# A change to a kernel

A Trainium2 kernel in Tile. Each change is traced through the code before it is run; then its result is given, and at the end why.

## The inputs

From the reference program:

~~~python
D_MODEL = 1024
BATCH = 1
SEQ = 1024
DEPTH = 2
N_AB_LAYERS = (DEPTH + 1) // 2
N_C_LAYERS = DEPTH // 2
RG_WIDTH = D_MODEL
RG_BLOCKS = 8
RG_BLOCK_DIM = RG_WIDTH // RG_BLOCKS
RG_CONV = 4
RG_C = 8.0
HG_WIDTH = D_MODEL
HG_HEAD_DIM = 128
HG_HEADS = HG_WIDTH // HG_HEAD_DIM
HG_CHUNK = 64
AB_IN_WIDTH = 2 * RG_WIDTH + 4 * HG_WIDTH
AB_MIX_WIDTH = RG_WIDTH + HG_WIDTH
AB_SPLITS = [RG_WIDTH, 2 * RG_WIDTH, 2 * RG_WIDTH + HG_WIDTH,
             2 * RG_WIDTH + 2 * HG_WIDTH, 2 * RG_WIDTH + 3 * HG_WIDTH]
RW_WIDTH = 2 * D_MODEL
RW_HEAD_DIM = 64
RW_HEADS = RW_WIDTH // RW_HEAD_DIM
RW_LORA = 64
RMS_EPS = 1e-6
GN_EPS = 64e-5
kernel_name = "hybrid_rglru_hgrn2_rwkv7_trunk"
_first_inputs = setup_inputs
_narrow_inputs = setup_inputs
~~~

The reference program's inputs, by name, type and shape:

~~~text
x: float32 [1, 1024, 1024]
ab_norm_g: float32 [1, 1024]
ab_w_in: float32 [1, 1024, 6144]
rg_conv_w: float32 [1, 4, 1024]
rg_conv_b: float32 [1, 1024]
rg_w_a: float32 [1, 8, 128, 128]
rg_b_a: float32 [1, 1024]
rg_w_x: float32 [1, 8, 128, 128]
rg_b_x: float32 [1, 1024]
rg_lambda: float32 [1, 1024]
hg_lb_logits: float32 [2, 1024]
hg_norm_g: float32 [1, 128]
ab_w_out: float32 [1, 2048, 1024]
c_norm_g: float32 [1, 1024]
c_mu: float32 [1, 6, 1024]
c_w_r: float32 [1, 1024, 2048]
c_w_k: float32 [1, 1024, 2048]
c_w_v: float32 [1, 1024, 2048]
c_w_g: float32 [1, 1024, 2048]
c_w0: float32 [1, 2048]
c_w1: float32 [1, 1024, 64]
c_w2: float32 [1, 64, 2048]
c_a0: float32 [1, 2048]
c_a1: float32 [1, 1024, 64]
c_a2: float32 [1, 64, 2048]
c_k_k: float32 [1, 2048]
c_k_a: float32 [1, 2048]
c_r_k: float32 [1, 32, 64]
c_lnx_g: float32 [1, 2048]
c_lnx_b: float32 [1, 2048]
c_w_o: float32 [1, 2048, 1024]
final_g: float32 [1024]
~~~

## The kernel

This version passes the check below. Parts that the changes do not touch are left out, as marked.

~~~python
import math
from contextlib import ExitStack
import concourse.bass as bass
import concourse.tile as tile
from concourse import mybir
from concourse.masks import make_identity
from concourse._compat import with_exitstack
F32 = mybir.dt.float32
F32R = mybir.dt.float32r
U32 = mybir.dt.uint32
AF = mybir.ActivationFunctionType
ALU = mybir.AluOpType
AX = mybir.AxisListType
PSUM = bass.MemoryType.PSUM
DRAM = bass.MemoryType.DRAM
P = 128
T = 1024
D = 1024
TH = 512
NK = D // P
NCH = TH // 64
NPAIR = 16
KAPPA = math.exp(-0.5)
@with_exitstack
def trunk_kernel(ctx: ExitStack, tc: tile.TileContext, I, out, dbg=None):
    nc = tc.nc
    V, S, G, PE = nc.vector, nc.scalar, nc.gpsimd, nc.tensor
    mult, add, sub = ALU.mult, ALU.add, ALU.subtract
    cp = ctx.enter_context(tc.tile_pool(name="cp", bufs=1))
    big = ctx.enter_context(tc.tile_pool(name="big", bufs=16))
    wp = ctx.enter_context(tc.tile_pool(name="wp", bufs=3))
    pp = ctx.enter_context(tc.tile_pool(name="pp", bufs=1, space=PSUM))
    dp = ctx.enter_context(tc.tile_pool(name="dp", bufs=1, space=DRAM))
    def pg(name):
        return pp.tile([P, 512], F32, tag="g", bufs=2, name=name)
    def pm(name):
        return pp.tile([P, 512], F32, tag="m", bufs=2, name=name)
    def pe_(name):
        return pp.tile([P, 512], F32, tag="e", bufs=1, name=name)
    def pq_(name):
        return pp.tile([P, 512], F32, tag="q", bufs=1, name=name)
    def ph_(name):
        return pp.tile([P, 512], F32, tag="h", bufs=1, name=name)
    def py_(name):
        return pp.tile([P, 512], F32, tag="y", bufs=1, name=name)
    def after(later, earlier):
        tc.add_manual_dep(later.ins, earlier.ins.name,
                          mybir.DependencyInfo(mybir.DependencyClass.NoSync, mybir.DependencyReason.DATA),
                          reason="order of activation tables")
    setup = ExitStack()
    tp = setup.enter_context(tc.tile_pool(name="tp", bufs=1))
    ident = cp.tile([P, P], F32, name="ident")
    make_identity(nc, ident)
    onesr = cp.tile([P, P], F32R, name="onesr")
    bdr = cp.tile([P, P], F32R, name="bdr")
    triu = cp.tile([P, P], F32, name="triu")
    rwm = cp.tile([P, P], F32, name="rwm")
    cols = cp.tile([P, 4], F32, name="cols")
# ... lines 59 to 62 left out
    sm64 = cp.tile([P, TH], F32, name="sm64")
# ... lines 64 to 67 left out
    strict = tp.tile([P, P], F32, name="strict")
# ... lines 69 to 75 left out
    tmpc = tp.tile([P, P], F32, name="tmpc")
# ... lines 77 to 80 left out
    cent = cp.tile([P, P], F32, name="cent")
    V.scalar_tensor_tensor(cent, tmpc, -1.0 / 64, ident, op0=mult, op1=add)
    groups = [
        [("ab_norm_g", 8), ("rg_conv_w", 32), ("rg_conv_b", 8), ("rg_b_a", 8), ("rg_b_x", 8),
# ... lines 85 to 89 left out
    for gi, grp in enumerate(groups):
        n = sum(r for _, r in grp)
        rows = tp.tile([P, P], F32, name=f"rows{gi}")
        r0 = 0
        for name, r in grp:
# ... lines 95 to 103 left out
            r0 += r
        ps = pm(f"prm_ps{gi}")
        PE.transpose(ps[:, :n], rows[:n, :], ident[:n, :n])
        pt = cp.tile([P, P], F32, name=f"prm{gi}")
        V.tensor_copy(pt[:, :n], ps[:, :n])
        r0 = 0
        for name, r in grp:
            prm[name] = pt[:, r0:r0 + r]
            r0 += r
    setup.close()
    lam = prm["rg_lambda"]
    small = cp.tile([P, 12, 8], F32, name="small")
    e_, y_, y2, hh, sp8, spn8, q0, q1, lb, omlb, q2, q3 = (small[:, i, :] for i in range(12))
    S.activation(e_, lam, AF.Abs)
    S.activation(e_, e_, AF.Exp, scale=-1.0)
    V.tensor_scalar(y_, e_, 2.0, None, op0=add)
    V.reciprocal(y_, y_)
    V.tensor_tensor(y_, y_, e_, op=mult)
    V.tensor_tensor(y2, y_, y_, op=mult)
    V.tensor_scalar(hh, y2, 1.0 / 17, 1.0 / 15, op0=mult, op1=add)
    for c in (13, 11, 9, 7, 5, 3, 1):
        V.tensor_tensor(hh, hh, y2, op=mult)
        V.tensor_scalar(hh, hh, 1.0 / c, None, op0=add)
    V.tensor_tensor(hh, hh, y_, op=mult)
    V.tensor_scalar(q0, lam, -1.0, 0.0, op0=mult, op1=ALU.max)
    V.scalar_tensor_tensor(q0, hh, 2.0, q0, op0=mult, op1=add)
    V.tensor_scalar(sp8, q0, 8.0, None, op0=mult)
# ... lines 131 to 137 left out
    V.tensor_tensor(q3, q3, q2, op=add)
    V.reciprocal(q3, q3)
    V.tensor_tensor(lb, q2, q3, op=mult)
    V.tensor_scalar(omlb, lb, -1.0, 1.0, op0=mult, op1=add)
    eye = cp.tile([P, 8, 32], F32, name="eye")
# ... lines 143 to 146 left out
    kam1 = cp.tile([P, 16], F32, name="kam1")
    V.tensor_scalar(kam1, prm["c_k_a"], -1.0, 1.0, op0=mult, op1=add)
    y0d = dp.tile([16, P, T], F32, name="y0d")
    h1d = dp.tile([T, D], F32, name="h1d")
    u1d = dp.tile([2, P, NK, TH], F32, name="u1d")
    rd = dp.tile([2, NPAIR, P, TH], F32, name="rd")
    gd = dp.tile([2, NPAIR, P, TH], F32, name="gd")
    y1d = dp.tile([16, P, T], F32, name="y1d")
    lod = dp.tile([2, 2, P, TH], F32, name="lod")
    def load_w(src, k, c, name):
        k2 = k // 2
        v = src.rearrange("(k p) c -> p k c", p=P)
        hs, ls = [], []
        for q in range(2):
            ks = slice(q * k2, (q + 1) * k2)
            st = wp.tile([P, k2, c], F32, tag="wst", bufs=2, name=f"wst_{name}")
            nc.sync.dma_start(st, v[:, ks])
            h, l = wsplit(st, k2, c, name)
            hs += [h[:, i] for i in range(k2)]
            ls += [l[:, i] for i in range(k2)]
        return hs, ls
    def wsplit(st, k2, c, name):
        h = wp.tile([P, k2, c], F32R, tag="wH", bufs=3, name=f"wH_{name}")
        l = wp.tile([P, k2, c], F32R, tag="wL", bufs=3, name=f"wL_{name}")
        G.tensor_scalar(h, st, 1.0, None, op0=mult)
        V.tensor_tensor(l, st, h.bitcast(F32), op=sub)
        return h, l
    def xtiles(name):
        return ([big.tile([P, TH], F32R, tag="xH", name=f"{name}H{k}") for k in range(NK)],
                [big.tile([P, TH], F32R, tag="xL", name=f"{name}L{k}") for k in range(NK)])
    def gemm(ps, w, xh, xl):
        h, l = w
        for k in range(NK):
            PE.matmul(ps, h[k], xh[k], start=(k == 0), stop=False)
            PE.matmul(ps, h[k], xl[k], start=False, stop=False)
            PE.matmul(ps, l[k], xh[k], start=False, stop=(k == NK - 1))
    def rms_rstd(pool, ss, n, width, name):
        v = pool.tile([P, n], F32, tag="rs_v", bufs=2, name=f"rsv_{name}")
        r = pool.tile([P, n], F32, tag="rs_r", bufs=2, name=f"rsr_{name}")
        t = pool.tile([P, n], F32, tag="rs_t", bufs=2, name=f"rst_{name}")
        V.tensor_scalar(v, ss, 1.0 / width, 1e-6, op0=mult, op1=add)
        S.activation(r, v, AF.Sqrt)
        V.reciprocal(r, r)
        V.tensor_tensor(t, r, r, op=mult)
        V.tensor_tensor(t, t, v, op=mult)
        V.tensor_scalar(t, t, -0.5, 1.5, op0=mult, op1=add)
        V.tensor_tensor(r, r, t, op=mult)
        return r
    def split(pool, x, shape, tag, name, bufs=2):
        h = pool.tile(shape, F32R, tag=tag + "h", bufs=bufs, name=f"{name}_h")
        l = pool.tile(shape, F32R, tag=tag + "l", bufs=bufs, name=f"{name}_l")
        S.copy(h, x)
        G.tensor_tensor(l, x, h.bitcast(F32), op=sub)
        return h, l
    def out_proj(hf, yd, W, finish):
        yH, yL = [], []
        for g in range(2):
            yh, yl = xtiles("y")
            yH += yh
            yL += yl
        for q in range(16):
            st = wp.tile([P, TH], F32, tag="wst", bufs=2, name="yst")
            nc.scalar.dma_start(st, yd[q, :, hf * TH:(hf + 1) * TH])
            S.copy(yH[q], st)
            V.tensor_tensor(yL[q], st, yH[q].bitcast(F32), op=sub)
        for dq in range(4):
            acc = [pg(f"acc{i}") for i in range(2)]
            for kp in range(4):
                wh, wl = load_w(W[kp * 512:(kp + 1) * 512, dq * 256:(dq + 1) * 256], 4, 256, "o")
                for j in range(4):
                    kt = kp * 4 + j
# ... lines 218 to 228 left out
    with tc.tile_pool(name="pre", bufs=1) as pre:
        for hf in range(2):
            ss = pre.tile([P, 4], F32, tag="ss", bufs=2, name=f"ss{hf}")
            xts = []
            for tb in range(4):
                xt = pre.tile([P, D], F32, tag="xt", bufs=6, name=f"xt{tb}")
                r0 = hf * TH + tb * P
                (nc.sync if tb % 2 else nc.scalar).dma_start(xt, x2[r0:r0 + P, :])
                jk = pre.tile([P, D], F32, tag="jk", bufs=2, name="jk")
# ... lines 238 to 254 left out
    w0 = l0.enter_context(tc.tile_pool(name="w0", bufs=1))
    def W0(tag, name=None, bufs=1, shape=(P, TH), dtype=F32):
        return w0.tile(list(shape), dtype, tag=tag, bufs=bufs, name=name or tag)
# ... lines 258 to 265 left out
    def wblock(c0, name):
        return load_w(Win[:, c0:c0 + P], NK, P, name)
# ... lines 268 to 276 left out
        for hf in range(2):
# ... lines 278 to 293 left out
        for hf in range(2):
# ... lines 295 to 327 left out
        for hf in range(2):
# ... lines 329 to 352 left out
        for hf in range(2):
# ... lines 354 to 357 left out
        wv = wblock(4096 + n * P, "v")
        vts = []
        for hf in range(2):
# ... lines 361 to 372 left out
        for hf in range(2):
# ... lines 374 to 431 left out
    with tc.tile_pool(name="e0", bufs=1) as e0:
        for hf in range(2):
            ht = e0.tile([P, 4, D], F32, tag="ht", bufs=1, name=f"ht{hf}")
            for tb in range(4):
                r0 = hf * TH + tb * P
                nc.scalar.dma_start(ht[:, tb, :], x2[r0:r0 + P, :])
            def fin0(tb, cs, acc):
                V.tensor_tensor(ht[:, tb, cs], acc, ht[:, tb, cs], op=add)
            out_proj(hf, y0d, I["ab_w_out"][0], fin0)
            ss = e0.tile([P, 4], F32, tag="ss", bufs=2, name=f"ss1{hf}")
            for tb in range(4):
                r0 = hf * TH + tb * P
                nc.sync.dma_start(h1d[r0:r0 + P, :], ht[:, tb, :])
                jk = e0.tile([P, D], F32, tag="jk", bufs=2, name="jk")
# ... lines 446 to 448 left out
            for tb in range(4):
                hh_ = e0.tile([P, D], F32, tag="hs", bufs=4, name=f"hs{tb}")
                V.tensor_scalar(hh_, ht[:, tb, :], rstd[:, tb:tb + 1], None, op0=mult)
                hs.append(hh_)
            for k in range(NK):
# ... lines 454 to 456 left out
                uk = e0.tile([P, TH], F32, tag="uk", bufs=3, name="uk")
                S.activation(uk, ps, AF.Copy, scale=prm["c_norm_g"][:, k:k + 1])
                nc.sync.dma_start(u1d[hf, :, k, :], uk)
    if dbg is not None and "h1" in dbg:
        nc.sync.dma_start(dbg["h1"], h1d)
        return
    sper = cp.tile([P, NPAIR, 64], F32, name="sper")
    def shifted(pool, hf, k, tu="u", td="dl"):
        u = pool.tile([P, TH + 1], F32, tag=tu, bufs=2 if tu == "u" else 1, name="u")
        nc.sync.dma_start(u[:, 1:], u1d[hf, :, k, :])
        if hf == 0:
            G.memset(u[:, 0:1], 0.0)
        else:
            nc.sync.dma_start(u[:, 0:1], u1d[0, :, k, TH - 1:TH])
        dl = pool.tile([P, TH], F32, tag=td, bufs=1, name="dl")
        G.tensor_tensor(dl, u[:, 0:TH], u[:, 1:TH + 1], op=sub)
        return u[:, 1:TH + 1], dl
    def mix(x, u, dl, i, k, xh, xl):
        V.scalar_tensor_tensor(x, dl, prm["c_mu"][:, i * 8 + k:i * 8 + k + 1], u, op0=mult, op1=add)
        S.copy(xh, x)
        G.tensor_tensor(xl, x, xh.bitcast(F32), op=sub)
    with tc.tile_pool(name="gr", bufs=1) as gr:
        ws = []
        for w1 in ("c_w1", "c_a1"):
            hs, ls = [], []
            v = I[w1][0].rearrange("(k p) c -> p k c", p=P)
            for q in range(2):
                st = wp.tile([P, 4, P], F32, tag="wst", bufs=2, name="l1st")
                for d in range(2):
                    nc.sync.dma_start(st[:, :, d * 64:(d + 1) * 64], v[:, q * 4:q * 4 + 4])
                h = gr.tile([P, 4, P], F32R, name=f"{w1}h{q}")
                l = gr.tile([P, 4, P], F32R, name=f"{w1}l{q}")
                S.copy(h, st)
                V.tensor_tensor(l, st, h.bitcast(F32), op=sub)
                hs += [h[:, i] for i in range(4)]
                ls += [l[:, i] for i in range(4)]
            ws.append((hs, ls))
        for hf in range(2):
            pss = [pm("lora"), pm("lora")]
            for k in range(NK):
                u, dl = shifted(gr, hf, k)
                for j, i in ((0, 1), (1, 4)):
                    xh = gr.tile([P, TH], F32R, tag="lxh", bufs=2, name="lxh")
                    xl = gr.tile([P, TH], F32R, tag="lxl", bufs=2, name="lxl")
                    mix(gr.tile([P, TH], F32, tag="xm", bufs=2, name="xm"), u, dl, i, k, xh, xl)
                    h, l = ws[j]
                    PE.matmul(pss[j], h[k], xh, start=(k == 0), stop=False)
                    PE.matmul(pss[j], h[k], xl, start=False, stop=False)
                    PE.matmul(pss[j], l[k], xh, start=False, stop=(k == NK - 1))
            for j, act in ((0, AF.Tanh), (1, AF.Copy)):
                f = gr.tile([P, TH], F32, tag="lf", bufs=2, name="lf")
                S.activation(f, pss[j], act)
                nc.sync.dma_start(lod[hf, j], f)
        for i, nm, W in ((5, "g", I["c_w_g"][0]), (0, "r", I["c_w_r"][0])):
            xs = []
            for hf in range(2):
                xh, xl = xtiles(nm)
                for k in range(NK):
                    u, dl = shifted(gr, hf, k)
                    x = gr.tile([P, TH], F32, tag="xm", bufs=2, name="xm")
                    mix(x, u, dl, i, k, xh[k], xl[k])
                xs.append((xh, xl))
            for p in range(NPAIR):
                w = load_w(W[:, p * P:(p + 1) * P], NK, P, nm)
                for hf in range(2):
                    ps = pg("gr")
                    gemm(ps, w, *xs[hf])
                    o = gr.tile([P, TH], F32, tag="gro", bufs=3, name="gro")
                    if nm == "g":
                        lact = S.activation(o, ps, AF.Sigmoid)
                        V.tensor_tensor(o, ps, o, op=mult)
                        nc.scalar.dma_start(gd[hf, p], o)
                    else:
                        S.copy(o, ps)
                        nc.scalar.dma_start(rd[hf, p], o)
    hr = (slice(0, 64), slice(64, 128))
    ur = (slice(64, 128), slice(0, 64))
    identr = cp.tile([P, P], F32R, name="identr")
    V.tensor_copy(identr, ident)
    id2r = cp.tile([P, 64], F32R, name="id2r")
    for h in range(2):
        V.tensor_copy(id2r[hr[h]], ident[hr[h], hr[h]])
    cw0n = cp.tile([P, 16], F32, name="cw0n")
    ca0n = cp.tile([P, 16], F32, name="ca0n")
    V.tensor_scalar(cw0n, prm["c_w0"], -1.0, None, op0=mult)
    V.tensor_scalar(ca0n, prm["c_a0"], -1.0, None, op0=mult)
    u1 = ctx.enter_context(ExitStack())
    w1p = u1.enter_context(tc.tile_pool(name="w1", bufs=1))
    def W1(tag, bufs=1, shape=(P, TH), dtype=F32, name=None):
        return w1p.tile(list(shape), dtype, tag=tag, bufs=bufs, name=name or tag)
    def ch(t, w=64):
        return t.rearrange("p (c t) -> p c t", t=w)
    xkv = {}
    lor = {}
    def stage_x(hf):
        xk, xv = xtiles("xk"), xtiles("xv")
        for k in range(NK):
            u, dl = shifted(w1p, hf, k, "lam", "sig")
            mix(W1("ysq", name="xm"), u, dl, 2, k, xk[0][k], xk[1][k])
            mix(W1("gt", name="xm"), u, dl, 3, k, xv[0][k], xv[1][k])
        fl = W1("lorl", dtype=F32R)
        res = []
        for j in range(2):
            f = W1("k", name="lf")
            nc.sync.dma_start(f, lod[hf, j])
            fh = W1(f"lorh{j}", dtype=F32R)
            S.copy(fh, f)
            V.tensor_tensor(fl[hr[j]], f[hr[j]], fh[hr[j]].bitcast(F32), op=sub)
            res.append(fh)
        lor[hf] = (res[0], res[1], fl)
        xkv[hf] = (xk, xv)
    def lora2(w2, p, hf, j):
        st = W1("l2st", shape=(P, P))
        for q in range(2):
            nc.scalar.dma_start(st[q * 64:(q + 1) * 64, :], w2[:, p * P:(p + 1) * P])
        hl = W1("l2hl", shape=(P, P), dtype=F32R)
        G.tensor_scalar(hl, st, 1.0, None, op0=mult)
        h2 = W1("l2h", shape=(P, P), dtype=F32R)
        G.tensor_scalar(h2[0:64], hl[0:64].bitcast(F32), 1.0, None, op0=mult)
        G.tensor_tensor(h2[64:128], st[64:128], hl[64:128].bitcast(F32), op=sub)
        ps = pe_("lora2")
        PE.matmul(ps, h2, lor[hf][j], start=True, stop=False)
        PE.matmul(ps, hl[hr[j]], lor[hf][2][hr[j]], start=False, stop=True)
        return ps
    tabs = S.preload_act_table_set("natural_log_exp_and_others")
    after(tabs, lact)
    def sigmoid(o, ps, nbias):
        e_ = S.activation(o, ps, AF.Exp, scale=-1.0, bias=nbias)
        after(e_, tabs)
        S.activation(o, o, AF.Ln, bias=1.0)
        S.activation(o, o, AF.Exp, scale=-1.0)
    def stage_g(u):
        hf, p = u["hf"], u["p"]
        cs = slice(p * P, (p + 1) * P)
        wk = load_w(I["c_w_k"][0][:, cs], NK, P, "k")
        pk = pg("pk")
        gemm(pk, wk, *xkv[hf][0])
        u["kr"] = W1("kr", bufs=2)
        S.copy(u["kr"], pk)
        wv = load_w(I["c_w_v"][0][:, cs], NK, P, "v")
        pv = pg("pv")
        gemm(pv, wv, *xkv[hf][1])
        u["vT"] = W1("vT", bufs=2)
        S.copy(u["vT"], pv)
    def halves(tag, bufs, shape):
        return [W1(tag, bufs=bufs, shape=shape) for _ in range(2)]
    def stage_a(u):
        hf, p = u["hf"], u["p"]
        pv1 = slice(p, p + 1)
        kr, vT = u["kr"], u["vT"]
        rt = W1("r")
        nc.scalar.dma_start(rt, rd[hf, p])
        bv = W1("bv", bufs=3)
        psw = lora2(I["c_w2"][0], p, hf, 0)
        sig = W1("sig")
        sigmoid(sig, psw, cw0n[:, pv1])
        psa = lora2(I["c_a2"][0], p, hf, 1)
        a = W1("a")
        sigmoid(a, psa, ca0n[:, pv1])
        V.tensor_tensor_scan(sig, sm64, sig, 0.0, op0=mult, op1=add)
        lamt = W1("lam", shape=(P, NCH, 65))
        G.memset(lamt[:, :, 0:1], 1.0)
        S.activation(lamt[:, :, 1:65], ch(sig), AF.Exp, scale=-KAPPA)
        lc = W1("lc", bufs=3, shape=(P, NCH))
        G.tensor_scalar(lc, lamt[:, :, 64], 1.0, None, op0=mult)
        li = sig
        S.activation(li, sig, AF.Exp, scale=KAPPA)
        k = W1("k")
        S.activation(k, a, AF.Identity, scale=prm["c_k_a"][:, pv1], bias=kam1[:, pv1])
        V.tensor_tensor(k, kr, k, op=mult)
        sq = bv
        S.activation(sq, kr, AF.Square, scale=prm["c_k_k"][:, pv1])
        sqh, sql = split2(sq, "sq")
        pn = pe_("pn")
        PE.matmul(pn, bdr, sqh, start=True, stop=False)
        PE.matmul(pn, bdr, sql, start=False, stop=True)
        V.tensor_scalar(sq, pn, 1e-24, None, op0=ALU.max)
        S.activation(sq, sq, AF.Ln)
        S.activation(sq, sq, AF.Exp, scale=-0.5)
        kk = kr
        V.scalar_tensor_tensor(kk, kr, prm["c_k_k"][:, pv1], sq, op0=mult, op1=mult)
        pt = W1("P", bufs=2, shape=(P, NCH, P))
        bk = W1("BK", shape=(P, NCH, P))
        V.scalar_tensor_tensor(pt[:, :, 0:64], ch(kk), -1.0, lamt[:, :, 0:64], op0=mult, op1=mult)
        V.tensor_tensor(pt[:, :, 64:128], ch(rt), lamt[:, :, 1:65], op=mult)
        G.tensor_tensor(kk, kk, a, op=mult)
        for h in range(2):
            G.tensor_tensor(bk[hr[h], :, h * 64:h * 64 + 64], ch(k)[hr[h]], ch(li)[hr[h]], op=mult)
            V.tensor_tensor(bk[hr[h], :, 64 - h * 64:128 - h * 64], ch(kk)[hr[h]], ch(li)[hr[h]], op=mult)
        V.scalar_tensor_tensor(rt, rt, prm["c_r_k"][:, pv1], k, op0=mult, op1=mult)
        bh, bl = split2(rt, "sq")
        pb = pe_("pb")
        PE.matmul(pb, bdr, bh, start=True, stop=False)
        PE.matmul(pb, bdr, bl, start=False, stop=True)
        V.tensor_tensor(bv, pb, vT, op=mult)
        uv = halves("uv", 5, (P, 2, 4, 64))
        pvt = pm("pvt")
        for c in range(NCH):
            for h in range(2):
                PE.matmul(pvt[hr[h], c * 64:(c + 1) * 64], vT[hr[h], c * 64:(c + 1) * 64], cent[hr[h], hr[h]],
                          start=True, stop=True, tile_position=(h * 64, h * 64))
        for q in range(2):
            for h in range(2):
                S.copy(uv[q][hr[h], h], pvt[hr[h], q * 256:(q + 1) * 256].rearrange("p (c v) -> p c v", v=64))
        am = halves("am", 5, (P, 2, 4, P))
        nd = dp.tile([2, 2, NCH, 32, 32], F32, tag="nd", bufs=2, name="nd")
        for q in range(2):
            for h in range(2):
                pa = pm("pa")
                for c in range(4):
                    PE.matmul(pa[:, c * P:(c + 1) * P], bk[hr[h], q * 4 + c, :], pt[hr[h], q * 4 + c, :],
                              start=True, stop=True)
                V.tensor_tensor(am[q][:, h], pa.rearrange("p (c t) -> p c t", t=P),
                                rwm.unsqueeze(1).broadcast_to([P, 4, P]), op=mult)
                for b in range(2):
                    r0 = ur[h].start + b * 32
                    nc.sync.dma_start(nd[h, b, q * 4:q * 4 + 4].rearrange("c m t -> m c t"),
                                      am[q][r0:r0 + 32, h, :, b * 32:(b + 1) * 32])
        nb = W1("nb", shape=(P, 32, 32))
        for g in range(4):
            nc.sync.dma_start(nb[g * 32:(g + 1) * 32], nd.rearrange("h b c m t -> (h b c) m t"))
        pat = pm("pat")
        for c in range(NCH):
            for h in range(2):
                PE.matmul(pat[ur[h], c * 64:(c + 1) * 64], pt[hr[h], c, 0:64], ident[hr[h], hr[h]],
                          start=True, stop=True, tile_position=(hr[h].start, ur[h].start))
        atm = W1("atm", bufs=2, shape=(P, NCH, 64))
        S.copy(atm.rearrange("p c k -> p (c k)"), pat)
        bkt = W1("bkt", bufs=2, shape=(P, 2, NCH, 64))
        for h in range(2):
            pbt = pm("pbt")
            for c in range(NCH):
                PE.transpose(pbt[:, c * 64:(c + 1) * 64], bk[hr[h], c, :], ident[hr[h], hr[h]])
            S.copy(bkt[:, h].rearrange("p c d -> p (c d)"), pbt)
        pr0 = pm("pr0")
        for c in range(NCH):
            for h in range(2):
                PE.matmul(pr0[ur[h], c * 64:(c + 1) * 64], am[c // 4][hr[h], h, c % 4, 0:64],
                          uv[c // 4][hr[h], h, c % 4, :], start=True, stop=True,
                          tile_position=(hr[h].start, ur[h].start))
        rs = W1("rs", bufs=2, shape=(P, NCH, 64))
        S.copy(rs.rearrange("p c v -> p (c v)"), pr0)
        u.update(pt=pt, am=am, bkt=bkt, atm=atm, uv=uv, bv=bv, nb=nb, lc=lc, rs=rs)
    def split2(x, tag):
        h = W1(tag + "h", dtype=F32R)
        l = W1(tag + "l", dtype=F32R)
        S.copy(h, x)
        G.tensor_tensor(l, x, h.bitcast(F32), op=sub)
        return h, l
    def stage_b(u):
        am, nb = u["am"], u["nb"]
        xd = dp.tile([2, 2, NCH, 32, 32], F32, tag="xd", bufs=2, name="xd")
        xi = W1("xi", shape=(P, 8, 32))
        G.tensor_scalar(xi, eye, 1.0, None, op0=mult)
        tmp = W1("itmp", shape=(P, 256))
        for m in range(0, 31):
            w = 31 - m
            n = m // 4 + 1
            t3 = tmp[:, 0:n * w].rearrange("p (i t) -> p i t", t=w)
            V.tensor_tensor(t3, xi[:, 0:n, m:m + 1].broadcast_to([P, n, w]),
                            nb[:, m:m + 1, m + 1:32].broadcast_to([P, n, w]), op=mult)
            V.tensor_tensor(xi[:, 0:n, m + 1:32], xi[:, 0:n, m + 1:32], t3, op=add)
        xt = W1("xt", shape=(P, NCH, 64))
        x1 = W1("x1", shape=(P, NCH, 32))
        for g in range(4):
            nc.sync.dma_start(xd.rearrange("h b c (s g) t -> g (h b c) s t", g=4)[g], xi[g * 32:(g + 1) * 32])
        for h in range(2):
            r0 = ur[h].start
            G.memset(xt[r0 + 32:r0 + 64, :, 0:32], 0.0)
            for b in range(2):
                nc.sync.dma_start(xt[r0 + b * 32:r0 + (b + 1) * 32, :, b * 32:(b + 1) * 32],
                                  xd[h, b].rearrange("c m t -> m c t"))
            V.transpose(x1[r0:r0 + 32].rearrange("p c t -> p (c t)"), xt[r0:r0 + 32, :, 0:32])
        pl = pq_("pl")
        for c in range(NCH):
            for h in range(2):
                r0 = ur[h].start
                ra, rb = slice(r0, r0 + 32), slice(r0 + 32, r0 + 64)
                PE.matmul(pl[rb, c * 32:c * 32 + 32], am[c // 4][ra, h, c % 4, 32:64], x1[ra, c, :],
                          start=True, stop=True, tile_position=(r0, r0 + 32))
        for h in range(2):
            rb = slice(ur[h].start + 32, ur[h].start + 64)
            S.copy(x1[rb].rearrange("p c t -> p (c t)"), pl[rb, 0:256])
        pl2 = pq_("pl2")
        for c in range(NCH):
            for h in range(2):
                r0 = ur[h].start
                ra, rb = slice(r0, r0 + 32), slice(r0 + 32, r0 + 64)
                PE.matmul(pl2[ra, c * 32:c * 32 + 32], x1[rb, c, :], xt[rb, c, 32:64], start=True, stop=True,
                          tile_position=(r0 + 32, r0))
        for h in range(2):
            ra = slice(ur[h].start, ur[h].start + 32)
            S.copy(xt[ra, :, 32:64], pl2[ra, 0:256].rearrange("p (c t) -> p c t", t=32))
        u["xt"] = xt
    def stage_s(u):
        hf, p = u["hf"], u["p"]
        xt, lc, pt, am, bkt, atm, uv, rs = (u[n_] for n_ in ("xt", "lc", "pt", "am", "bkt", "atm", "uv", "rs"))
        def cs(c):
            return slice(c * 64, c * 64 + 64)
        p1 = pq_("p1")
        for c in range(NCH):
            for h in range(2):
                PE.matmul(p1[ur[h], cs(c)], xt[ur[h], c, :], atm[ur[h], c, :], start=True, stop=True,
                          tile_position=(ur[h].start, ur[h].start))
        t1 = W1("t1", shape=(P, NCH, 64))
        S.copy(t1.rearrange("p c k -> p (c k)"), p1)
        p0 = pq_("p0")
        for c in range(NCH):
            for h in range(2):
                PE.matmul(p0[ur[h], cs(c)], xt[ur[h], c, :], rs[ur[h], c, :], start=True, stop=True,
                          tile_position=(ur[h].start, ur[h].start))
        for q in range(2):
            V.tensor_copy(uv[q][ur[0], 0], p0[ur[0], q * 256:(q + 1) * 256].rearrange("p (c v) -> p c v", v=64))
            S.copy(uv[q][ur[1], 1], p0[ur[1], q * 256:(q + 1) * 256].rearrange("p (c v) -> p c v", v=64))
        p2 = pq_("p2")
        mi = PE.matmul(p2, identr, id2r.unsqueeze(1).broadcast_to([P, NCH, 64]), start=True, stop=False,
                       skip_group_check=True)
        for c in range(NCH):
            for h in range(2):
                m_ = PE.matmul(p2[hr[h], cs(c)], t1[ur[h], c, :], bkt[ur[h], h, c, :], start=False, stop=True,
                               tile_position=(ur[h].start, hr[h].start), skip_group_check=True)
                after(m_, mi)
        gm = W1("gm", shape=(P, NCH, 64))
        S.copy(gm.rearrange("p c k -> p (c k)"), p2)
        p3 = pq_("p3")
        for c in range(NCH):
            for h in range(2):
                PE.matmul(p3[hr[h], cs(c)], t1[ur[h], c, :], am[c // 4][ur[h], h, c % 4, 64:128], start=True,
                          stop=True, tile_position=(ur[h].start, hr[h].start))
        rp = W1("rp", shape=(P, NCH, 64))
        V.tensor_tensor(rp, p3.rearrange("p (c t) -> p c t", t=64), pt[:, :, 64:128], op=add)
        ph = ph_("ph")
        f = [None, None]
        for c in range(NCH):
            for h in range(2):
                m_ = PE.matmul(ph[hr[h], cs(c)], bkt[:, h, c, :], uv[c // 4][:, h, c % 4, :], start=(c == 0),
                               stop=False, skip_group_check=True)
                if c == 0:
                    f[h] = m_
                else:
                    after(m_, f[h])
        sts = W1("sts", shape=(P, NCH, 64))
        st = None if hf == 0 else sper[:, p, :]
        sl = []
        for c in range(NCH):
            sl.append(st)
            last = c == NCH - 1
            if last and hf == 1:
                break
            if st is not None:
                for h in range(2):
                    PE.matmul(ph[hr[h], cs(c)], gm[hr[h], c, :], st[hr[h], :], start=False, stop=True,
                              tile_position=(hr[h].start, hr[h].start), skip_group_check=True)
            nst = sper[:, p, :] if last else sts[:, c, :]
            V.tensor_scalar(nst, ph[:, cs(c)], lc[:, c:c + 1], None, op0=mult)
            st = nst
        py = py_("py")
        f = [None, None]
        for c in range(NCH):
            for h in range(2):
                m_ = PE.matmul(py[hr[h], cs(c)], uv[c // 4][:, h, c % 4, :], am[c // 4][:, h, c % 4, 64:128],
                               start=(c == 0), stop=False, skip_group_check=True)
                if c == 0:
                    f[h] = m_
                else:
                    after(m_, f[h])
        for c in range(NCH):
            if sl[c] is not None:
                for h in range(2):
                    PE.matmul(py[hr[h], cs(c)], sl[c][hr[h], :], rp[hr[h], c, :], start=False, stop=True,
                              tile_position=(hr[h].start, hr[h].start), skip_group_check=True)
        u["py"] = py
    def stage_n(u):
        hf, p = u["hf"], u["p"]
        pv1 = slice(p, p + 1)
        py = u["py"]
        gt = W1("gt")
        nc.scalar.dma_start(gt, gd[hf, p])
        ysq = W1("ysq")
        S.activation(ysq, py, AF.Square)
        yh, yl = split2(ysq, "sq")
        pvr = pq_("pvr")
        PE.matmul(pvr, bdr, yh, start=True, stop=False)
        PE.matmul(pvr, bdr, yl, start=False, stop=True)
        S.activation(ysq, pvr, AF.Ln, scale=1.0 / 64, bias=epsgn)
        S.activation(ysq, ysq, AF.Exp, scale=-0.5)
        V.tensor_tensor(ysq, py, ysq, op=mult)
        V.scalar_tensor_tensor(ysq, ysq, prm["c_lnx_g"][:, pv1], u["bv"], op0=mult, op1=add)
        V.scalar_tensor_tensor(gt, ysq, prm["c_lnx_b"][:, pv1], gt, op0=add, op1=mult)
        nc.sync.dma_start(y1d[p, :, hf * TH:(hf + 1) * TH], gt)
    units = [dict(hf=hf, p=p) for hf in range(2) for p in range(NPAIR)]
    n = len(units)
    for s in range(-3, n + 1):
# ... lines 850 to 856 left out
            stage_a(units[s + 2])
        if s + 3 < n:
            if units[s + 3]["p"] == 0:
                stage_x(units[s + 3]["hf"])
            stage_g(units[s + 3])
    u1.close()
    with tc.tile_pool(name="fp", bufs=1) as fp:
        fgb = fp.tile([P, D], F32, name="fgb")
        nc.sync.dma_start(fgb, I["final_g"].rearrange("(o d) -> o d", o=1).broadcast_to([P, D]))
        for hf in range(2):
            ht = fp.tile([P, 4, D], F32, tag="hf", bufs=2, name="hf")
            nc.scalar.dma_start(ht, h1d[hf * TH:(hf + 1) * TH, :].rearrange("(b p) d -> p b d", p=P))
            def fin1(tb, c_, acc):
                V.tensor_tensor(ht[:, tb, c_], acc, ht[:, tb, c_], op=add)
            out_proj(hf, y1d, I["c_w_o"][0], fin1)
            ss = fp.tile([P, 4], F32, tag="ssf", bufs=2, name="ssf")
            for tb in range(4):
                jk = fp.tile([P, D], F32, tag="jk", bufs=2, name="jkf")
# ... lines 875 to 880 left out
_INS = ["x", "ab_norm_g", "ab_w_in", "rg_conv_w", "rg_conv_b", "rg_w_a", "rg_b_a", "rg_w_x", "rg_b_x",
        "rg_lambda", "hg_lb_logits", "hg_norm_g", "ab_w_out", "c_norm_g", "c_mu", "c_w_r", "c_w_k", "c_w_v",
        "c_w_g", "c_w0", "c_w1", "c_w2", "c_a0", "c_a1", "c_a2", "c_k_k", "c_k_a", "c_r_k", "c_lnx_g",
        "c_lnx_b", "c_w_o", "final_g"]
_OUTS = [((1, 1024, 1024), "float32")]
def kernel(**inputs):
# ... lines 887 to 893 left out
    for name in _INS:
        a = _np.ascontiguousarray(inputs[name])
        arrays[f"in_{name}_dram"] = a
        args[name] = nc.dram_tensor(f"in_{name}_dram", a.shape, _mybir.dt.from_np(a.dtype), kind="ExternalInput").ap()
    shape, dtype = _OUTS[0]
    o = nc.dram_tensor("out_0_dram", shape, _mybir.dt.from_np(_np.dtype(dtype)), kind="ExternalOutput").ap()
    with _tile.TileContext(nc, schedule_with_timeline_sim=True) as tc:
        trunk_kernel(tc, args, o)
    r = _run(nc, [arrays], core_ids=[0])
    return r.results[0]["out_0_dram"]
~~~

## The check

Each version is built for the chip and then run in the instruction-level simulator with its race detector on. The run must end, and the outputs must be finite and agree with the reference within bounds. A version can fail by a data race, a semaphore race, a deadlock, NaN or inf, wrong values, a read of memory that it has not written, or a refusal by the build. The simulator fills memory that was never written with NaN and refuses most reads of bytes that still belong to an earlier tile. Tile gives a tile its slot at its first write; tiles of one tag take their slots in the order in which the code first writes them, while other ready work may be reordered; a deadlock over slots is found when the kernel is built. The race detector takes semaphore waits and drains, with what follows from them, as order. Queue order serves between TensorE's matmuls and transposes, except in the row-tile case below; on another engine it does not order a compute instruction's write after an earlier compute instruction's read, whatever the distance. It also counts as data races, when nothing orders them, two engines on one PSUM bank and 32-partition quadrant, reads included; two matmuls from different row tiles of one tiling mode into one bank and quadrant; and two Pool instructions in which different Q7 cores both read or both write the same 16 partitions, the cores being counted from each operand's start partition. A wait on an engine's compute instruction covers its earlier compute instructions. Most reads of SBUF or PSUM bytes last written under another tensor's name are refused, padding included.

## Change 1, to the kernel above

~~~diff
--- before.py
+++ after.py
@@ -27,22 +27,15 @@
     V, S, G, PE = nc.vector, nc.scalar, nc.gpsimd, nc.tensor
     mult, add, sub = ALU.mult, ALU.add, ALU.subtract
     cp = ctx.enter_context(tc.tile_pool(name="cp", bufs=1))
-    big = ctx.enter_context(tc.tile_pool(name="big", bufs=16))
     wp = ctx.enter_context(tc.tile_pool(name="wp", bufs=3))
-    pp = ctx.enter_context(tc.tile_pool(name="pp", bufs=1, space=PSUM))
+    bigs = ExitStack()
+    big = [bigs.enter_context(tc.tile_pool(name="big", bufs=16))]
+    pp = [bigs.enter_context(tc.tile_pool(name="pp", bufs=1, space=PSUM))]
+    nb_ = [dict(g=3, m=2, q=2, e=1)]
     dp = ctx.enter_context(tc.tile_pool(name="dp", bufs=1, space=DRAM))
-    def pg(name):
-        return pp.tile([P, 512], F32, tag="g", bufs=2, name=name)
-    def pm(name):
-        return pp.tile([P, 512], F32, tag="m", bufs=2, name=name)
-    def pe_(name):
-        return pp.tile([P, 512], F32, tag="e", bufs=1, name=name)
-    def pq_(name):
-        return pp.tile([P, 512], F32, tag="q", bufs=1, name=name)
-    def ph_(name):
-        return pp.tile([P, 512], F32, tag="h", bufs=1, name=name)
-    def py_(name):
-        return pp.tile([P, 512], F32, tag="y", bufs=1, name=name)
+    def bank(tag):
+        return lambda name: pp[0].tile([P, 512], F32, tag=tag, bufs=nb_[0][tag], name=name)
+    pg, pm, pe_, pq_, ph_, py_ = (bank(t) for t in "gmeqhy")
     def after(later, earlier):
         tc.add_manual_dep(later.ins, earlier.ins.name,
                           mybir.DependencyInfo(mybir.DependencyClass.NoSync, mybir.DependencyReason.DATA),
@@ -151,6 +144,7 @@
     u1d = dp.tile([2, P, NK, TH], F32, name="u1d")
     rd = dp.tile([2, NPAIR, P, TH], F32, name="rd")
     gd = dp.tile([2, NPAIR, P, TH], F32, name="gd")
+    vd = dp.tile([2, NPAIR, P, TH], F32, name="vd")
     y1d = dp.tile([16, P, T], F32, name="y1d")
     lod = dp.tile([2, 2, P, TH], F32, name="lod")
     def load_w(src, k, c, name):
@@ -172,8 +166,8 @@
         V.tensor_tensor(l, st, h.bitcast(F32), op=sub)
         return h, l
     def xtiles(name):
-        return ([big.tile([P, TH], F32R, tag="xH", name=f"{name}H{k}") for k in range(NK)],
-                [big.tile([P, TH], F32R, tag="xL", name=f"{name}L{k}") for k in range(NK)])
+        return ([big[0].tile([P, TH], F32R, tag="xH", name=f"{name}H{k}") for k in range(NK)],
+                [big[0].tile([P, TH], F32R, tag="xL", name=f"{name}L{k}") for k in range(NK)])
     def gemm(ps, w, xh, xl):
         h, l = w
         for k in range(NK):
@@ -507,7 +501,7 @@
                 f = gr.tile([P, TH], F32, tag="lf", bufs=2, name="lf")
                 S.activation(f, pss[j], act)
                 nc.sync.dma_start(lod[hf, j], f)
-        for i, nm, W in ((5, "g", I["c_w_g"][0]), (0, "r", I["c_w_r"][0])):
+        for i, nm, W in ((5, "g", I["c_w_g"][0]), (0, "r", I["c_w_r"][0]), (3, "v", I["c_w_v"][0])):
             xs = []
             for hf in range(2):
                 xh, xl = xtiles(nm)
@@ -528,7 +522,7 @@
                         nc.scalar.dma_start(gd[hf, p], o)
                     else:
                         S.copy(o, ps)
-                        nc.scalar.dma_start(rd[hf, p], o)
+                        nc.scalar.dma_start((rd if nm == "r" else vd)[hf, p], o)
     hr = (slice(0, 64), slice(64, 128))
     ur = (slice(64, 128), slice(0, 64))
     identr = cp.tile([P, P], F32R, name="identr")
@@ -540,7 +534,11 @@
     ca0n = cp.tile([P, 16], F32, name="ca0n")
     V.tensor_scalar(cw0n, prm["c_w0"], -1.0, None, op0=mult)
     V.tensor_scalar(ca0n, prm["c_a0"], -1.0, None, op0=mult)
+    bigs.close()
     u1 = ctx.enter_context(ExitStack())
+    big[0] = u1.enter_context(tc.tile_pool(name="big1", bufs=8))
+    pp[0] = u1.enter_context(tc.tile_pool(name="pp1", bufs=1, space=PSUM))
+    nb_[0] = dict(g=1, e=1, m=2, q=2, h=1, y=1)
     w1p = u1.enter_context(tc.tile_pool(name="w1", bufs=1))
     def W1(tag, bufs=1, shape=(P, TH), dtype=F32, name=None):
         return w1p.tile(list(shape), dtype, tag=tag, bufs=bufs, name=name or tag)
@@ -549,22 +547,21 @@
     xkv = {}
     lor = {}
     def stage_x(hf):
-        xk, xv = xtiles("xk"), xtiles("xv")
+        xk = xtiles("xk")
         for k in range(NK):
-            u, dl = shifted(w1p, hf, k, "lam", "sig")
+            u, dl = shifted(w1p, hf, k, "lam", "a")
             mix(W1("ysq", name="xm"), u, dl, 2, k, xk[0][k], xk[1][k])
-            mix(W1("gt", name="xm"), u, dl, 3, k, xv[0][k], xv[1][k])
         fl = W1("lorl", dtype=F32R)
         res = []
         for j in range(2):
-            f = W1("k", name="lf")
+            f = W1("gt", name="lf")
             nc.sync.dma_start(f, lod[hf, j])
             fh = W1(f"lorh{j}", dtype=F32R)
             S.copy(fh, f)
             V.tensor_tensor(fl[hr[j]], f[hr[j]], fh[hr[j]].bitcast(F32), op=sub)
             res.append(fh)
         lor[hf] = (res[0], res[1], fl)
-        xkv[hf] = (xk, xv)
+        xkv[hf] = xk
     def lora2(w2, p, hf, j):
         st = W1("l2st", shape=(P, P))
         for q in range(2):
@@ -590,25 +587,21 @@
         cs = slice(p * P, (p + 1) * P)
         wk = load_w(I["c_w_k"][0][:, cs], NK, P, "k")
         pk = pg("pk")
-        gemm(pk, wk, *xkv[hf][0])
-        u["kr"] = W1("kr", bufs=2)
+        gemm(pk, wk, *xkv[hf])
+        u["kr"] = W1("kr", bufs=3)
         S.copy(u["kr"], pk)
-        wv = load_w(I["c_w_v"][0][:, cs], NK, P, "v")
-        pv = pg("pv")
-        gemm(pv, wv, *xkv[hf][1])
-        u["vT"] = W1("vT", bufs=2)
-        S.copy(u["vT"], pv)
     def halves(tag, bufs, shape):
         return [W1(tag, bufs=bufs, shape=shape) for _ in range(2)]
     def stage_a(u):
         hf, p = u["hf"], u["p"]
         pv1 = slice(p, p + 1)
-        kr, vT = u["kr"], u["vT"]
+        kr = u["kr"]
+        vb = W1("vb")
+        nc.scalar.dma_start(vb, vd[hf, p])
         rt = W1("r")
         nc.scalar.dma_start(rt, rd[hf, p])
-        bv = W1("bv", bufs=3)
         psw = lora2(I["c_w2"][0], p, hf, 0)
-        sig = W1("sig")
+        sig = W1("sig", bufs=2)
         sigmoid(sig, psw, cw0n[:, pv1])
         psa = lora2(I["c_a2"][0], p, hf, 1)
         a = W1("a")
@@ -617,14 +610,14 @@
         lamt = W1("lam", shape=(P, NCH, 65))
         G.memset(lamt[:, :, 0:1], 1.0)
         S.activation(lamt[:, :, 1:65], ch(sig), AF.Exp, scale=-KAPPA)
-        lc = W1("lc", bufs=3, shape=(P, NCH))
+        lc = W1("lc", bufs=4, shape=(P, NCH))
         G.tensor_scalar(lc, lamt[:, :, 64], 1.0, None, op0=mult)
         li = sig
         S.activation(li, sig, AF.Exp, scale=KAPPA)
-        k = W1("k")
+        k = W1("k", bufs=2)
         S.activation(k, a, AF.Identity, scale=prm["c_k_a"][:, pv1], bias=kam1[:, pv1])
         V.tensor_tensor(k, kr, k, op=mult)
-        sq = bv
+        sq = W1("sqa")
         S.activation(sq, kr, AF.Square, scale=prm["c_k_k"][:, pv1])
         sqh, sql = split2(sq, "sq")
         pn = pe_("pn")
@@ -635,7 +628,7 @@
         S.activation(sq, sq, AF.Exp, scale=-0.5)
         kk = kr
         V.scalar_tensor_tensor(kk, kr, prm["c_k_k"][:, pv1], sq, op0=mult, op1=mult)
-        pt = W1("P", bufs=2, shape=(P, NCH, P))
+        pt = W1("P", bufs=3, shape=(P, NCH, P))
         bk = W1("BK", shape=(P, NCH, P))
         V.scalar_tensor_tensor(pt[:, :, 0:64], ch(kk), -1.0, lamt[:, :, 0:64], op0=mult, op1=mult)
         V.tensor_tensor(pt[:, :, 64:128], ch(rt), lamt[:, :, 1:65], op=mult)
@@ -648,16 +641,8 @@
         pb = pe_("pb")
         PE.matmul(pb, bdr, bh, start=True, stop=False)
         PE.matmul(pb, bdr, bl, start=False, stop=True)
-        V.tensor_tensor(bv, pb, vT, op=mult)
-        uv = halves("uv", 5, (P, 2, 4, 64))
-        pvt = pm("pvt")
-        for c in range(NCH):
-            for h in range(2):
-                PE.matmul(pvt[hr[h], c * 64:(c + 1) * 64], vT[hr[h], c * 64:(c + 1) * 64], cent[hr[h], hr[h]],
-                          start=True, stop=True, tile_position=(h * 64, h * 64))
-        for q in range(2):
-            for h in range(2):
-                S.copy(uv[q][hr[h], h], pvt[hr[h], q * 256:(q + 1) * 256].rearrange("p (c v) -> p c v", v=64))
+        bv = W1("bv", bufs=4)
+        V.tensor_tensor(bv, pb, vb, op=mult)
         am = halves("am", 5, (P, 2, 4, P))
         nd = dp.tile([2, 2, NCH, 32, 32], F32, tag="nd", bufs=2, name="nd")
         for q in range(2):
@@ -680,23 +665,15 @@
             for h in range(2):
                 PE.matmul(pat[ur[h], c * 64:(c + 1) * 64], pt[hr[h], c, 0:64], ident[hr[h], hr[h]],
                           start=True, stop=True, tile_position=(hr[h].start, ur[h].start))
-        atm = W1("atm", bufs=2, shape=(P, NCH, 64))
+        atm = W1("atm", bufs=3, shape=(P, NCH, 64))
         S.copy(atm.rearrange("p c k -> p (c k)"), pat)
-        bkt = W1("bkt", bufs=2, shape=(P, 2, NCH, 64))
+        bkt = W1("bkt", bufs=3, shape=(P, 2, NCH, 64))
         for h in range(2):
             pbt = pm("pbt")
             for c in range(NCH):
                 PE.transpose(pbt[:, c * 64:(c + 1) * 64], bk[hr[h], c, :], ident[hr[h], hr[h]])
             S.copy(bkt[:, h].rearrange("p c d -> p (c d)"), pbt)
-        pr0 = pm("pr0")
-        for c in range(NCH):
-            for h in range(2):
-                PE.matmul(pr0[ur[h], c * 64:(c + 1) * 64], am[c // 4][hr[h], h, c % 4, 0:64],
-                          uv[c // 4][hr[h], h, c % 4, :], start=True, stop=True,
-                          tile_position=(hr[h].start, ur[h].start))
-        rs = W1("rs", bufs=2, shape=(P, NCH, 64))
-        S.copy(rs.rearrange("p c v -> p (c v)"), pr0)
-        u.update(pt=pt, am=am, bkt=bkt, atm=atm, uv=uv, bv=bv, nb=nb, lc=lc, rs=rs)
+        u.update(pt=pt, am=am, bkt=bkt, atm=atm, bv=bv, nb=nb, lc=lc)
     def split2(x, tag):
         h = W1(tag + "h", dtype=F32R)
         l = W1(tag + "l", dtype=F32R)
@@ -705,6 +682,25 @@
         return h, l
     def stage_b(u):
         am, nb = u["am"], u["nb"]
+        vT = W1("vT")
+        nc.scalar.dma_start(vT, vd[u["hf"], u["p"]])
+        uv = halves("uv", 4, (P, 2, 4, 64))
+        pvt = pq_("pvt")
+        for c in range(NCH):
+            for h in range(2):
+                PE.matmul(pvt[hr[h], c * 64:(c + 1) * 64], vT[hr[h], c * 64:(c + 1) * 64], cent[hr[h], hr[h]],
+                          start=True, stop=True, tile_position=(h * 64, h * 64))
+        for q in range(2):
+            for h in range(2):
+                S.copy(uv[q][hr[h], h], pvt[hr[h], q * 256:(q + 1) * 256].rearrange("p (c v) -> p c v", v=64))
+        pr0 = pq_("pr0")
+        for c in range(NCH):
+            for h in range(2):
+                PE.matmul(pr0[ur[h], c * 64:(c + 1) * 64], am[c // 4][hr[h], h, c % 4, 0:64],
+                          uv[c // 4][hr[h], h, c % 4, :], start=True, stop=True,
+                          tile_position=(hr[h].start, ur[h].start))
+        rs = W1("rs", bufs=2, shape=(P, NCH, 64))
+        S.copy(rs.rearrange("p c v -> p (c v)"), pr0)
         xd = dp.tile([2, 2, NCH, 32, 32], F32, tag="xd", bufs=2, name="xd")
         xi = W1("xi", shape=(P, 8, 32))
         G.tensor_scalar(xi, eye, 1.0, None, op0=mult)
@@ -716,7 +712,7 @@
             V.tensor_tensor(t3, xi[:, 0:n, m:m + 1].broadcast_to([P, n, w]),
                             nb[:, m:m + 1, m + 1:32].broadcast_to([P, n, w]), op=mult)
             V.tensor_tensor(xi[:, 0:n, m + 1:32], xi[:, 0:n, m + 1:32], t3, op=add)
-        xt = W1("xt", shape=(P, NCH, 64))
+        xt = W1("xt", bufs=2, shape=(P, NCH, 64))
         x1 = W1("x1", shape=(P, NCH, 32))
         for g in range(4):
             nc.sync.dma_start(xd.rearrange("h b c (s g) t -> g (h b c) s t", g=4)[g], xi[g * 32:(g + 1) * 32])
@@ -747,7 +743,7 @@
         for h in range(2):
             ra = slice(ur[h].start, ur[h].start + 32)
             S.copy(xt[ra, :, 32:64], pl2[ra, 0:256].rearrange("p (c t) -> p c t", t=32))
-        u["xt"] = xt
+        u.update(xt=xt, uv=uv, rs=rs)
     def stage_s(u):
         hf, p = u["hf"], u["p"]
         xt, lc, pt, am, bkt, atm, uv, rs = (u[n_] for n_ in ("xt", "lc", "pt", "am", "bkt", "atm", "uv", "rs"))
@@ -795,7 +791,7 @@
                     f[h] = m_
                 else:
                     after(m_, f[h])
-        sts = W1("sts", shape=(P, NCH, 64))
+        sts = W1("sts", bufs=2, shape=(P, NCH, 64))
         st = None if hf == 0 else sper[:, p, :]
         sl = []
         for c in range(NCH):
@@ -860,6 +856,9 @@
                 stage_x(units[s + 3]["hf"])
             stage_g(units[s + 3])
     u1.close()
+    big[0] = ctx.enter_context(tc.tile_pool(name="big2", bufs=16))
+    pp[0] = ctx.enter_context(tc.tile_pool(name="pp2", bufs=1, space=PSUM))
+    nb_[0] = dict(g=4)
     with tc.tile_pool(name="fp", bufs=1) as fp:
         fgb = fp.tile([P, D], F32, name="fgb")
         nc.sync.dma_start(fgb, I["final_g"].rearrange("(o d) -> o d", o=1).broadcast_to([P, D]))
~~~

### Trace

1. The hunks in order.
 - Pools: `big` and `pp` become one-element lists, opened on `bigs`. `bank(tag)` reads its buffer count from `nb_[0]`, first g=3, m=2, q=2, e=1.
 - `vd` is a new DRAM tile of the shape of `rd`, and `xtiles` uses `big[0]`.
 - The `gr` loop gains `(3, "v", ...)` and stores to `vd`.
 - `bigs.close()` is added, then `big1` (8 slots), `pp1` (g1 e1 m2 q2 h1 y1) and `w1`.
 - `stage_x` loses `xv`. The `dl` tile moves to tag "a" and `lf` to tag "gt".
 - `stage_g` loses v, and kr gets 3 slots.
 - `stage_a` gains `vb` and `sqa`; sig, k, lc, P, bv, atm and bkt grow; uv, pvt, pr0 and rs move out.
 - `stage_b` gains vT, uv, pvt, pr0 and rs on tag q; xt gets 2 slots.
 - `stage_s` gets sts with 2 slots.
 - The tail opens `big2` (16) and `pp2` (g=4).

2. Do the PSUM totals fit? The first phase has 3+2+2+1 = 8 banks. `pp1` has 1+1+2+2+1+1 = 8. `pp2` has 4. The Trainium skill's PSUM page gives 8 banks of 2 KiB per partition, and each tile is 512 fp32, one bank. All three phases fit provided one pool closes before the next opens. `bigs.close()` stands before `pp1`, and `u1.close()` before `pp2`.

3. Do the lambdas map correctly? `pg, pm, pe_, pq_, ph_, py_` unpack "gmeqhy": g, m, e, q, h, y. A first-phase call of `ph_` or `py_` would raise a KeyError. The printed code calls them only in `stage_s`. hg_block and rg_block are partly left out, so their calls cannot be checked. After `u1.close()` only g exists. `out_proj` prints `pg(f"acc{i}")`, and its remaining lines are also unseen.

4. Is pool nesting kept? SBUF opens cp, wp, big; `gr` closes before `bigs.close()`, so big is on top. The dp pool opened later is DRAM. Next come big1, pp1 and w1 on `u1`, closed together, then big2 and pp2 on `ctx`. No SBUF or PSUM pool is closed beneath a live one.

5. SBUF in the w1 phase, in 2048-byte units per partition.
 - Growth: kr +1, bv +1, vb +1, sig +1, k +1, sqa +1, P +2, atm +1, bkt +2, xt +1, sts +1 = 13.
 - Shrinkage: vT -1, uv -1. The net is 11 units, 22528 bytes, plus a small lc slot.
 - big1 holds 2 tags x 8 x 2048 = 32768 bytes against 65536 before.
 - The phase therefore shrinks by about 10 KB. The gr and fp phases keep 16 slots per tag.

6. Who writes `vd` before it is read? For nm "v" the else arm runs `nc.scalar.dma_start((rd if nm == "r" else vd)[hf, p], o)` for all 16 p and both hf. Index i=3 and `c_w_v` match the removed `mix(..., 3, ...)` and `load_w`. The readers are `vb` in stage_a and `vT` in stage_b. Tile tracks the DRAM tile, so each load waits on the store's completion. The DMA page requires that wait, since two DMAs are not ordered by their queue.

7. Can the third pass through `gr` run out of x slots? Each pass first-writes 16 xH and 16 xL tiles; the previous pass's last readers are its own gemms, earlier in the code. The v tiles wait for the r gemms, which need nothing later. No cycle forms. `lact` remains the last Sigmoid of "g", so `after(tabs, lact)` still points to an earlier instruction.

8. `big1` with 8 slots: stage_x(0) takes 8 xH and 8 xL. At s=13, s+3=16 has p=0, so stage_x(1) takes the same slots. Their last readers are the gemms of stage_g(15), traced at s=12. The slots are therefore freed in code order.

9. What is the loop order? Lines 850 to 856 are left out. The passing code suggests it: with one slot of xt, stage_s(s) likely precedes stage_b(s+1), with one slot of nb stage_b(s+1) likely precedes stage_a(s+2), and with one bank of y stage_n(s-1) likely comes before stage_s(s). The changed slots are taken against that order.
 - uv, 4 slots: at stage_b(1), unit 0's two halves have already met their readers in stage_s(0). At most 4 are needed at any s, the last unit 31 included.
 - am, 5 slots: stage_b reads `am[...][hr[h], h, c % 4, 0:64]` for pr0. At stage_a(s+2), unit s+1 holds 2 for stage_s and unit s+2 takes 2.
 - rs, 2 slots, and vT, 1 slot: both are consumed before the next stage_b needs the same slot.
 - bv, 4 slots: units s..s+2 are live at stage_a, so three are needed.
 - kr, 3 slots: stage_a(s+2) is finished in code when stage_g(s+3) writes.

10. Single-slot tags in stage_x: does "a" close on itself? `shifted(w1p, hf, k, "lam", "a")` gives `bufs=1` for both, agreeing with `W1("a")` and `W1("lam")`. At s=13 stage_a(15) has already used a and lam. "gt" holds two successive lf tiles, and the first is read by `S.copy(fh, f)` and the V subtraction before the second is loaded. stage_n's gt was used earlier. The tags k and sig, which now have 2 slots, are no longer touched by stage_x, so no tag has mixed counts.

11. Is the Pool write of `dl` into slot "a" safe after Pool's own read `G.tensor_tensor(kk, kk, a)`? Both cover partitions 0 to 127, so core k meets only its own 16 partitions. The write after the read still needs an edge. It is a slot hand-over, and `BassTileRelease` depends on all accessors, which supplies it.

12. Tag q in stage_b: pvt, pr0, pl, pl2. For pvt, h=0 runs on row tile 0 into partitions 0-63 and h=1 on row tile 64 into 64-127. For pr0, h=0 goes from row 0 to 64-127 and h=1 from row 64 to 0-63. Within one bank each quadrant sees one row tile. Does a third tile reuse pvt's bank before the copies? The four `S.copy(uv[q][hr[h], h], ...)` are its accessors, so pl waits for all four, and pr0 has the other bank. The row-tile change is thus separated by a semaphore.

13. Are the moved values fully written? pvt covers 8 chunks x 64 columns on both halves, and the copies fill `uv[q][hr[h], h]`. pr0 reads exactly those parts. stage_s fills `uv[q][ur[0], 0]` and `uv[q][ur[1], 1]` before ph reads `uv[...][:, h]`. A new xt slot gets diagonal blocks by DMA, zeros by memset, and columns 32:64 of `ra` by `S.copy`. Everything read later is covered.

14. sq separated from bv: `sq = W1("sqa")` is written by Square, read by split2, and rewritten by max, Ln and Exp for kk. The tags are "sqa", "sqh" and "sql", so nothing collides. bv is first written by `V.tensor_tensor(bv, pb, vb, op=mult)`, one PSUM and one SBUF input, legal on VectorE. pb has one bank on tag e and no later reader.

15. Dictionary keys: stage_s asks for xt, uv and rs, supplied by `u.update(xt=xt, uv=uv, rs=rs)`; pt, am, bkt, atm and lc come from stage_a. `u["vT"]` has no remaining printed reader. `sts` with 2 slots is separate for two neighbouring units. The seeded ph, p2 and py groups keep their `after` edges and one start per quadrant.

16. Weighing: no failure was found. The riskiest new access is pr0 and pvt sharing the q banks in stage_b, and the four copies plus the slot release close it. What remains is unseen: first-phase use of h or y (refusal by the build), and the reuse of PSUM across pools. The forecast is a pass.

Verdict before the run: it passes the check (chance of passing: 86 in 100).

### Result

The version passed the check.

## Why change 1 passed

A near version deadlocked:

~~~text
DeadlockException: Deadlock detected!
Tile ht1_6613 (needed by I-6614, InstDMACopy from kernel.py::440) is waiting for a slot of tag 'ht' of pool 'e0' (bufs=1); all of that tag's slots are held by ht0_5433.
Tile acc1_5535 (needed by I-5554, InstMatmult from kernel.py::224) is waiting for a slot of tag 'g' of pool 'pp' (bufs=1); all of that tag's slots are held by acc0_5534.
Tile wst_o_5662 (needed by I-5663, InstDMACopy from kernel.py::166) is waiting for a slot of tag 'wst' of pool 'wp' (bufs=2); all of that tag's slots are held by wst_o_5602, wst_o_5656.
[cut]
~~~

From that version to this one:

~~~diff
--- before.py
+++ after.py
@@ -22,5 +22,4 @@
 NPAIR = 16
 KAPPA = math.exp(-0.5)
-GB = 1
 @with_exitstack
 def trunk_kernel(ctx: ExitStack, tc: tile.TileContext, I, out, dbg=None):
@@ -32,18 +31,10 @@
     bigs = ExitStack()
     big = [bigs.enter_context(tc.tile_pool(name="big", bufs=16))]
-    pp = ctx.enter_context(tc.tile_pool(name="pp", bufs=1, space=PSUM))
+    pp = [bigs.enter_context(tc.tile_pool(name="pp", bufs=1, space=PSUM))]
+    nb_ = [dict(g=3, m=2, q=2, e=1)]
     dp = ctx.enter_context(tc.tile_pool(name="dp", bufs=1, space=DRAM))
-    def pg(name):
-        return pp.tile([P, 512], F32, tag="g", bufs=GB, name=name)
-    def pm(name):
-        return pp.tile([P, 512], F32, tag="m", bufs=2, name=name)
-    def pe_(name):
-        return pp.tile([P, 512], F32, tag="e", bufs=1, name=name)
-    def pq_(name):
-        return pp.tile([P, 512], F32, tag="q", bufs=2, name=name)
-    def ph_(name):
-        return pp.tile([P, 512], F32, tag="h", bufs=1, name=name)
-    def py_(name):
-        return pp.tile([P, 512], F32, tag="y", bufs=1, name=name)
+    def bank(tag):
+        return lambda name: pp[0].tile([P, 512], F32, tag=tag, bufs=nb_[0][tag], name=name)
+    pg, pm, pe_, pq_, ph_, py_ = (bank(t) for t in "gmeqhy")
     def after(later, earlier):
         tc.add_manual_dep(later.ins, earlier.ins.name,
@@ -547,4 +538,6 @@
     u1 = ctx.enter_context(ExitStack())
     big[0] = u1.enter_context(tc.tile_pool(name="big1", bufs=8))
+    pp[0] = u1.enter_context(tc.tile_pool(name="pp1", bufs=1, space=PSUM))
+    nb_[0] = dict(g=1, e=1, m=2, q=2, h=1, y=1)
     w1p = u1.enter_context(tc.tile_pool(name="w1", bufs=1))
     def W1(tag, bufs=1, shape=(P, TH), dtype=F32, name=None):
@@ -865,4 +858,6 @@
     u1.close()
     big[0] = ctx.enter_context(tc.tile_pool(name="big2", bufs=16))
+    pp[0] = ctx.enter_context(tc.tile_pool(name="pp2", bufs=1, space=PSUM))
+    nb_[0] = dict(g=4)
     with tc.tile_pool(name="fp", bufs=1) as fp:
         fgb = fp.tile([P, D], F32, name="fgb")
~~~

The change gives tag `q` two banks. In the `w1` phase, with the other tags kept as they were, that forces `g` down to one, since 1+1+2+2+1+1 is already 8. The place where this could break is `out_proj`: `acc = [pg(f"acc{i}") for i in range(2)]`, whose two accumulators need two `g` slots together.

The near version used a single PSUM pool throughout, with `bufs=GB` and `GB = 1`. Its message shows `acc1_5535` waiting for tag `g`, with the only slot held by `acc0_5534`. Both likely stay open across the weight pieces of `for kp in range(4)`; the matmul lines are left out. The waits on `wst` and `ht` likely follow from that stall.

This version rebuilds the PSUM pool for each phase. `nb_ = [dict(g=3, m=2, q=2, e=1)]` covers the first `out_proj`, and `nb_[0] = dict(g=4)` covers the last. `g=1` holds only between `bigs.close()` and `u1.close()`. There the printed code's only `g` tile is `pk`, which `S.copy(u["kr"], pk)` drains before the next unit needs the bank.

The deciding rule comes from the message and Tile's slot rule: tiles live together need as many slots. The deadlock arose in the build, so nothing reached a chip.

The trace in hindsight. The forecast was right, but the deciding count was not made. Step 2 sums banks (8, 8 and 4, all correct). Step 3 quotes `pg(f"acc{i}")` without setting its two live tiles against g=3 and g=4. Step 16 ranks pvt and pr0 as the riskiest access, whereas the near version broke on `g`.

Step 1 is false in "gains vT, uv, pvt, pr0 and rs on tag q": only pvt and pr0 use tag `q`; the others have their own SBUF tags. Step 5's 13, 11 and 22528 recount correctly.

Step 9 infers the loop order around left-out lines, and step 3 leaves the unseen blocks open. The pass settles the step 3 and step 16 doubts about first-phase `h` or `y` calls and PSUM reuse across pools, in the simulator only.

To carry over. When a change lowers a PSUM tag's slot count or splits a pool by phase, count for each phase how many tiles of that tag a helper holds open at once, as well as the sum of banks.
